# A change to a kernel

A Trainium2 kernel in Tile. Each change is traced through the code before it is run; then its result is given, and at the end why.

## The inputs

From the reference program:

~~~python
D_MODEL = 1024
BATCH = 1
SEQ = 1024
DEPTH = 2
GRID_W = 64
CTX_LEN = 256
CHUNK = 64
ROPE_THETA = 10000.0
RET_HEADS = 4
RET_DH = 64
RET_W = RET_HEADS * RET_DH
GLA_HEADS = 4
GLA_DK = 48
GLA_DV = 96
GLA_KW = GLA_HEADS * GLA_DK
GLA_VW = GLA_HEADS * GLA_DV
GLA_RANK = 16
GLA_TAU = 16.0
RWKV_HEADS = 6
RWKV_DH = 64
RWKV_W = RWKV_HEADS * RWKV_DH
RWKV_W_RANK = 64
RWKV_A_RANK = 64
RWKV_G_RANK = 128
MIX_W = RET_W + GLA_VW + RWKV_W
RET_COLS = (RET_W, RET_W, RET_W, RET_W)
GLA_COLS = (GLA_KW, GLA_KW, GLA_VW, GLA_VW, GLA_RANK, GLA_RANK)
RWKV_COLS = (RWKV_W, RWKV_W, RWKV_W, RWKV_W_RANK, RWKV_W_RANK, RWKV_A_RANK, RWKV_G_RANK)
RET_IN = 4 * RET_W
GLA_IN = 2 * GLA_KW + 2 * GLA_VW + 2 * GLA_RANK
RWKV_IN = 3 * RWKV_W + 2 * RWKV_W_RANK + RWKV_A_RANK + RWKV_G_RANK
IN_W = RET_IN + GLA_IN + RWKV_IN
FFN_HIDDEN = -(-8 * D_MODEL // (3 * 256)) * 256
kernel_name = "hybrid_retnet_gla_rwkv7_prefix_dit_block"
_first_inputs = setup_inputs
~~~

The reference program's inputs, by name, type and shape:

~~~text
x: float32 [1, 1024, 1024]
c: float32 [1, 1024]
ctx: float32 [1, 256, 1024]
c_ctx: float32 [1024]
w_mod: float32 [2, 1024, 6144]
b_mod: float32 [2, 6144]
norm_mix_pre: float32 [2, 1024]
norm_mix_post: float32 [2, 1024]
norm_ffn_pre: float32 [2, 1024]
norm_ffn_post: float32 [2, 1024]
w_in: float32 [2, 1024, 3680]
ret_norm: float32 [2, 256]
gla_wa2_f: float32 [2, 16, 192]
gla_ba_f: float32 [2, 192]
gla_wa2_b: float32 [2, 16, 192]
gla_ba_b: float32 [2, 192]
gla_norm: float32 [2, 96]
rw_conv: float32 [2, 3, 1472]
rw_w0_f: float32 [2, 384]
rw_w2_f: float32 [2, 64, 384]
rw_w0_b: float32 [2, 384]
rw_w2_b: float32 [2, 64, 384]
rw_a0: float32 [2, 384]
rw_a2: float32 [2, 64, 384]
rw_g2: float32 [2, 128, 384]
rw_k_k: float32 [2, 384]
rw_k_a: float32 [2, 384]
rw_r_k: float32 [2, 6, 64]
rw_ln_w: float32 [2, 384]
rw_ln_b: float32 [2, 384]
w_out: float32 [2, 1024, 1024]
w_ffn_gate: float32 [2, 1024, 2816]
w_ffn_up: float32 [2, 1024, 2816]
w_ffn_down: float32 [2, 2816, 1024]
~~~

## The kernel

This version passes the check below. Parts that the changes do not touch are left out, as marked.

~~~python
import numpy as np
import concourse.bass as bass
import concourse.tile as tile
from concourse import mybir
F32 = mybir.dt.float32
F32R = mybir.dt.float32r
BF16 = mybir.dt.bfloat16
I32 = mybir.dt.int32
AF = mybir.ActivationFunctionType
ALU = mybir.AluOpType
AX = mybir.AxisListType
PSUM = bass.MemoryType.PSUM
DRAM = bass.MemoryType.DRAM
D = 1024
KT = 8
CTX = 256
SEQ = 1024
TOK = CTX + SEQ
DEPTH = 2
FFN = 2816
HT = FFN // 128
IN_W = 3680
from itertools import chain
EV = 1
XB = 1
HG = 500
WR = 1
WM = 2
MB = 24
HI = 0
OF = 1
GR = 1.1
GB = 4
RB = 2
NB1 = 1
SR = 0
SK = 1
GA = 0
DT = 40
DU = 4
HT_ = 2000
TR = 10
TO = 10
TM = 0
MO = 1
XZ = 0
C2 = 1
NV = 2
PA = 7
NR = 2
AB = 5
HP = 5000,4500,4500
N1, N2 = 2,20
NS = 4
# ... lines 55 to 57 left out
PW = TOK + 1
BLK = [(0, 256), (256, 512), (768, 512)]
PCOL = [0, 257, 769]
VEC = [("norm_mix_pre", 8), ("norm_mix_post", 8), ("norm_ffn_pre", 8), ("norm_ffn_post", 8),
       ("rw_a0", 3), ("rw_k_k", 3), ("rw_k_a", 3), ("rw_r_k", 3), ("rw_ln_w", 3), ("rw_ln_b", 3),
       ("rw_w0_f", 3), ("rw_w0_b", 3), ("b_mod", 48)]
NVEC = sum(k for _, k in VEC)
def rw_where(u):
    ns = [(0, 1), (1, 0)][u // 2] if u < 4 else (u // 2, 11 - u // 2)
    return [(ns[0], u % 2), (ns[1], 1 - u % 2)]
def blk_of(i):
    if i < 2:
        return 0, 128 * i
    if i < 6:
        return 1, 128 * (i - 2)
    return 2, 128 * (i - 6)
def pcol(n):
    return 128 * n + (1 if n >= 2 else 0)
def host_constants():
# ... lines 77 to 124 left out
    c["gdiag"] = np.tile(2.0 * np.eye(64), (2, 1)).astype(f)
# ... lines 126 to 155 left out
class Kern:
    def __init__(self, nc, tc, I, out):
        self.nc, self.tc, self.I, self.out = nc, tc, I, out
        self.uid = 0
        self.table, self.tabled = None, []
        self.modT = {}
    def nm(self, s):
        self.uid += 1
        return f"{s}_{self.uid}"
    def pool(self, name, side=None, bufs=1, space=None):
        kw = dict(name=self.nm(name), bufs=bufs)
        if space is not None:
            kw["space"] = space
        else:
            kw["side"] = side
        if space != DRAM:
            kw["reuse_waits"] = "tile"
        g = self.tc.tile_pool(**kw)
        p = g.__enter__()
        return g, p
    def t(self, p, shape, tag, dt=F32, bufs=1):
        return p.tile(shape, dt, tag=tag, name=self.nm(tag), bufs=bufs)
    def pd(self):
        return self.psd.tile([128, 512], F32, tag="d", name=self.nm("pd"), bufs=self.nd)
    def pm(self):
        return self.psum.tile([128, 512], F32, tag="m", name=self.nm("pm"), bufs=self.banks[1])
    def pn(self):
        return (self.psum if self.banks[1] else self.psr).tile([128, 512], F32, tag="n", name=self.nm("pn"), bufs=self.banks[2])
    def pt(self, tag, bufs):
        return self.psum.tile([128, 512], F32, tag=tag, name=self.nm("p" + tag), bufs=bufs)
    def pr(self, tag, bufs):
        return self.psr.tile([128, 512], F32, tag=tag, name=self.nm("r" + tag), bufs=bufs)
    def open_psum(self, *banks):
        self.banks = (0, *banks)
        self.gpsum, self.psum = self.pool("psum", space=PSUM)
    def open_psd(self, nd=3):
        self.nd = nd
        self.gpsd, self.psd = self.pool("psd", space=PSUM)
        self.pd()
    TABLES = {AF.Exp: "natural_log_exp_and_others", AF.Ln: "natural_log_exp_and_others",
              AF.Tanh: "sigmoid_and_others", AF.Sigmoid: "sigmoid_and_others", AF.Silu: "silu_and_others"}
    def after(self, later, earlier):
        self.tc.add_manual_dep(
            later.ins, earlier.ins.name,
            mybir.DependencyInfo(mybir.DependencyClass.NoSync, mybir.DependencyReason.DATA), reason="table")
    def act(self, out, in_, f, bias=0.0, scale=1.0):
        tb = self.TABLES.get(f)
        if tb is not None and tb != self.table:
            ld = self.nc.scalar.preload_act_table_set(tb)
            for i in self.tabled:
                self.after(ld, i)
            self.table, self.tabled, self.load = tb, [], ld
        if isinstance(bias, str):
            bias = self.bias[bias][: out.shape[0]]
        i = self.nc.scalar.activation(out, in_, f, bias=bias, scale=scale)
        if tb is not None:
            self.after(i, self.load)
            self.tabled.append(i)
        return i
    def mm(self, out, l, r, start=True, stop=True, skip=False):
        return self.nc.tensor.matmul(out, l, r, start=start, stop=stop, skip_group_check=skip)
    def dma(self, out, in_):
        return self.nc.sync.dma_start(out=out, in_=in_)
    def setup(self):
        nc, I = self.nc, self.I
# ... lines 221 to 223 left out
        self.gG, self.G = self.pool("glob", side="left")
        G = self.G
        self.ident = self.t(G, [128, 128], "ident")
        self.dma(self.ident, I["ident"])
        self.ones = self.t(G, [128, 128], "ones")
        self.dma(self.ones, I["ones"])
        self.bones = self.t(G, [128, 128], "bones")
        self.dma(self.bones, I["bones"])
# ... lines 232 to 252 left out
    def vectors(self, l):
        vt = self.t(self.G, [128, NVEC + 36], f"vt{l}")
        self.dma(vt, self.I["vecs"][l])
        V, o = {}, 0
        for name, k in VEC:
            V[name] = vt[:, o:o + k]
            o += k
        V["taps"] = vt[:, o:o + 36].rearrange("p (k c) -> p k c", c=12)
        omka = self.t(self.G, [128, 3], f"omka{l}")
        self.nc.vector.tensor_scalar(omka, V["rw_k_a"], -1.0, 1.0, op0=ALU.mult, op1=ALU.add)
        V["omka"] = omka
        return V
    def silu_c(self):
        self.sc = self.t(self.G, [128, KT, 2], "silc")
        self.dma(self.sc, self.I["cc"])
        self.act(self.sc, self.sc, AF.Silu)
    def mod(self, l, V, p, parts, bufs):
        nc, I = self.nc, self.I
        if l not in self.modT:
            self.modT[l] = self.t(self.G, [128, 48, 2], f"modT{l}")
        mt = self.modT[l]
        for m in parts:
            ps = self.pn()
            for kt in range(KT):
                for hf in range(2):
                    w = self.t(p, [128, 512], "wmod", bufs=bufs)
                    self.dma(w, I["w_mod"][l, 128 * kt:128 * kt + 128, 1024 * m + 512 * hf:1024 * m + 512 * hf + 512])
                    for g in range(2):
                        q = 2 * hf + g
                        self.mm(ps[32 * q:32 * q + 2, 0:256], self.sc[:, kt, :], w[:, 256 * g:256 * g + 256],
                                start=(kt == 0), stop=(kt == KT - 1))
            row = self.t(p, [128, 256], "mrow", bufs=1)
            nc.vector.memset(row, 0.0)
            for g in range(4):
                nc.scalar.copy(row[32 * g:32 * g + 2, :], ps[32 * g:32 * g + 2, 0:256])
            pt = self.pn()
            for q in range(2):
                nc.tensor.transpose(pt[:, 128 * q:128 * q + 128], row[:, 128 * q:128 * q + 128], self.ident)
            bm = V["b_mod"][:, 8 * m:8 * m + 8].rearrange("p (g q) -> p g q", q=2)
            for s in range(2):
                nc.vector.tensor_tensor(
                    mt[:, 8 * m:8 * m + 8, s].rearrange("p (g q) -> p g q", q=2),
                    pt[:, 0:256].rearrange("p (q g r) -> p g q r", g=4, r=32)[:, :, :, s], bm, op=ALU.add)
    def mod_gain(self, l, V, part_scale, gname, add_one):
        nc = self.nc
        o = self.t(self.G, [128, KT, 2], f"gain{l}_{part_scale}")
        mt = self.modT[l][:, 8 * part_scale:8 * part_scale + 8, :]
        g = V[gname]
        for s in range(2):
            if add_one:
                nc.vector.scalar_tensor_tensor(o[:, :, s], mt[:, :, s], 1.0, g, op0=ALU.add, op1=ALU.mult)
            else:
                nc.vector.tensor_tensor(o[:, :, s], mt[:, :, s], g, op=ALU.mult)
        return o
    def rstd(self, x, b, dst, pe=False):
        nc = self.nc
        n = BLK[b][1]
        ps = self.pn()
        if pe:
            for kt in range(KT):
                sq = self.t(self.N, [128, 512], ("nsq", "nacc", "nacc2")[kt % 3], bufs=1)[:, :n]
                self.act(sq, x[:, kt, :], AF.Square)
                self.mm(ps[:, :n], self.ones, sq, start=kt == 0, stop=kt == KT - 1)
        else:
            acc = self.t(self.N, [128, 512], "nacc", bufs=1)[:, :n]
            acc2 = self.t(self.N, [128, 512], "nacc2", bufs=1)[:, :n]
            for kt in range(KT):
                if kt < 2:
                    self.act(acc2 if kt else acc, x[:, kt, :], AF.Square)
                    continue
                sq = self.t(self.N, [128, 512], "nsq", bufs=1)[:, :n]
                self.act(sq, x[:, kt, :], AF.Square)
                if kt % 2 == 0:
                    nc.vector.tensor_tensor(acc, acc, sq, op=ALU.add)
                else:
                    nc.gpsimd.tensor_tensor(acc2, acc2, sq, op=ALU.add)
            nc.vector.tensor_tensor(acc, acc, acc2, op=ALU.add)
            self.mm(ps[:, :n], self.ones, acc)
        self.act(dst, ps[:, :n], AF.Ln, bias="e6", scale=1.0 / D)
        self.act(dst, dst, AF.Exp, scale=-0.5)
    def split_norm(self, x, b, A, B, s, xh, xl, pe=False):
        nc = self.nc
        n = BLK[b][1]
        rs = self.t(self.N, [128, 512], "nrs", bufs=1)[:, :n]
        self.rstd(x, b, rs, pe)
        for kt in range(KT):
            v = self.t(self.N, [128, 512], "nv", bufs=NV)[:, :n]
            (nc.gpsimd if kt % 3 == 2 else nc.vector).tensor_tensor(v, x[:, kt, :], rs, op=ALU.mult)
            self.act(v, v, AF.Identity, bias=B[:, kt, s:s + 1], scale=A[:, kt, s:s + 1])
            nc.vector.tensor_copy(xh[:, kt, :], v)
            e = nc.gpsimd if kt % 2 else nc.vector
            e.tensor_tensor(xl[:, kt, :], v, xh[:, kt, :].bitcast(F32), op=ALU.subtract)
    def norm_here(self, x, b, A, B, s):
        n = BLK[b][1]
        rs = self.t(self.N, [128, 512], "nrs", bufs=1)[:, :n]
        self.rstd(x, b, rs)
        for kt in range(KT):
            (self.nc.gpsimd if kt % 3 == 2 else self.nc.vector).tensor_tensor(x[:, kt, :], x[:, kt, :], rs, op=ALU.mult)
            self.act(x[:, kt, :], x[:, kt, :], AF.Identity, bias=B[:, kt, s:s + 1], scale=A[:, kt, s:s + 1])
    def resid(self, f, b, gp, s, xsrc, xdst, pe=False, px=None):
        nc = self.nc
# ... lines 354 to 358 left out
        for kt in range(KT):
# ... lines 360 to 365 left out
    def xn_tiles(self, blocks):
        xh, xl = {}, {}
        for b in blocks:
            A = self.A2 if b == 2 else self.A01
            xh[b] = self.t(A, [128, KT, BLK[b][1]], f"xh{b}", F32R)
            xl[b] = self.t(A, [128, KT, BLK[b][1]], f"xl{b}", F32R)
        return xh, xl
    def weights(self, p, segs, width):
        nc = self.nc
        nk = 4 if width == 256 else KT
        bufs = 3 if width == 256 else 2
        wh, wl = ([self.t(p, [128, nk, width], f"{x}{width}", F32R, bufs=bufs) for _ in range(KT // nk)] for x in ("whi", "wlo"))
        kr = 4 if width == 256 else KT
        for h in range(width // 128):
            parts = [(max(o, 128 * h), min(o + s.shape[1], 128 * h + 128), o, s) for o, s in segs]
            parts = [x for x in parts if x[0] < x[1]]
            w = slice(128 * h, 128 * h + 128)
            for k0 in range(0, KT, kr):
                raw = self.t(p, [128, kr, 128], "wraw", bufs=2)
                if sum(b - a for a, b, _, _ in parts) < 128:
                    nc.gpsimd.memset(raw, 0.0)
                for a, b, o, s in parts:
                    self.dma(raw[:, :, a - 128 * h:b - 128 * h],
                             s[128 * k0:128 * (k0 + kr), a - o:b - o].rearrange("(k p) c -> p k c", p=128))
# ... lines 390 to 394 left out
    def evac(self, o, ps):
        (self.nc.vector.tensor_copy if EV else self.nc.scalar.copy)(o, ps)
    def dense_cm(self, ps, wh, wl, xh, xl, c0=0):
        for kt in range(KT):
            a, c = wh[kt][:, c0:c0 + 128], wl[kt][:, c0:c0 + 128]
            self.mm(ps, a, xh[:, kt, :], start=(kt == 0), stop=False)
            self.mm(ps, a, xl[:, kt, :], start=False, stop=False)
            self.mm(ps, c, xh[:, kt, :], start=False, stop=(kt == KT - 1))
    def dense_tm(self, ps, wh, wl, xh, xl):
        for kt in range(KT):
            self.mm(ps, xh[:, kt, :], wh[kt], start=(kt == 0), stop=False)
            self.mm(ps, xh[:, kt, :], wl[kt], start=False, stop=False)
            self.mm(ps, xl[:, kt, :], wh[kt], start=False, stop=(kt == KT - 1))
    def rwkv_in(self, l, V, W1, xh, xl, ctx_out):
        nc, I = self.nc, self.I
# ... lines 410 to 413 left out
        for tag, n, bufs in (("u", PW + 2, 2), ("keep", PW + 1, 1), ("c", PW, 4), ("tt", PW, 3), ("lgst", 512, 1), ("vt", 512, 1)):
            self.t(p, [128, n], tag, bufs=bufs)
        def run(gen, k):
            for _ in range(k):
                next(gen, None)
        w_in = I["w_in"][l]
        a2 = self.t(p, [64, 384], "a2")
# ... lines 421 to 432 left out
        NB = [(0, 512), (512, 512), (1024, 257)]
        def col(ct, wh, wl, c0, full, rows=128):
# ... lines 435 to 439 left out
            for b in range(3):
                if b == 0 and not full:
                    nc.gpsimd.memset(u[:, 1:257], 0.0)
                    continue
                n = BLK[b][1]
                ps = self.pd()
                self.dense_cm(ps[:, :n], wh, wl, xh[b], xl[b], c0)
                nc.scalar.copy(u[:rows, PCOL[b] + 1:PCOL[b] + 1 + n], ps[:rows, :n])
# ... lines 448 to 452 left out
            R = slice(0, rows)
            tp = V["taps"]
            self.act(c[R], u[R, 1:PW + 1], AF.Copy, scale=tp[R, 1, ct:ct + 1])
            nc.vector.scalar_tensor_tensor(c[R], u[R, 0:PW], tp[R, 0, ct:ct + 1], c[R], op0=ALU.mult, op1=ALU.add)
            nc.vector.scalar_tensor_tensor(c[R], u[R, 2:PW + 2], tp[R, 2, ct:ct + 1], c[R], op0=ALU.mult, op1=ALU.add)
            return c
        def seg(o, c, w):
            return (o, w_in[:, c:c + w])
        def zeros():
            if l:
                return
            zero = self.t(p, [128, PW], "a", bufs=AB)[:, 0:96]
            nc.gpsimd.memset(zero, 0.0)
            for im in self.XE:
                self.dma(im, zero.unsqueeze(1).to_broadcast([128, 24, 96]))
# ... lines 468 to 471 left out
        def wcol(i):
            if i % 2 == 0:
                segs = []
                for k in range(2):
                    c, w = cols[i + k]
                    segs.append(seg(128 * k, RW0 + c, w))
                    if w < 128:
                        segs.append(seg(128 * k + w, GLA0 + 1152, 32))
                pair[i // 2] = self.weights(W1, segs, 256)
            return (*pair[i // 2], 128 * (i % 2))
# ... lines 482 to 519 left out
        for j in range(3):
# ... lines 521 to 531 left out
            self.act(rn, rn, AF.Ln)
            self.act(rn, rn, AF.Exp, scale=-0.5)
            nc.vector.tensor_tensor(kk, kk, rn, op=ALU.mult)
            self.rw_row(l, 9 + j, kk)
# ... lines 536 to 542 left out
        for j in range(3):
            run(inv, 3)
            rc = col(3 + j, *wcol(6 + 2 * j), ctx_out)
            self.rw_row(l, j, rc)
            run(inv, 4)
# ... lines 548 to 573 left out
        run(inv, 100)
        g.__exit__(None, None, None)
    def rw_heads(self, t, e):
        return t.rearrange("p (j e) x -> p e j x", e=2)[:, e]
    def rw_masked(self, o, ps, m):
        self.nc.vector.tensor_tensor(o, ps, m.unsqueeze(1).to_broadcast([m.shape[0], 3, 64]), op=ALU.mult)
    def rw_P(self, p):
        P = self.t(p, [128, 2, 3, 66], "P")
        self.nc.gpsimd.memset(P[:, 0, :, 0:1], 1.0)
        self.nc.gpsimd.memset(P[:, 1, :, 65:66], 1.0)
        return P
    def rw_row(self, l, i, t, back=False):
        for c0, c1, o in ((0, 4, 0), (4, 20, pcol(2))):
            m = self.OPS[l][:, c0:c1, i, :]
            x = t[:, o:o + 64 * (c1 - c0)].rearrange("p (c x) -> p c x", x=64)
            self.dma(*((x, m) if back else (m, x)))
    def rw_load(self, l, P, X, u):
# ... lines 591 to 594 left out
        for d, (n, c) in enumerate(rw_where(u)):
# ... lines 596 to 602 left out
            cu, kk, kka = (X[:, d, o - lo:o - lo + 3] for o in ((12, 6, 9) if d else (6, 9, 12)))
            self.act(P[:, d, :, 1:65], cu, AF.Exp, scale=-half)
            self.act(cu, cu, AF.Exp, scale=half)
            r.append((cu, kk, kka))
        return r
    def rw_decayed(self, dst, ops, P):
        for d in range(2):
            self.nc.vector.tensor_tensor(dst[:, d, :, 0:64], ops[d][1], P[:, d, :, 2 * d:2 * d + 64], op=ALU.mult)
    def rw_inverses(self, l, p):
        nc = self.nc
        P = self.rw_P(p)
        for u in range(20):
            bi, w = u // 4, slice(6 * (u % 4), 6 * (u % 4) + 6)
            X = self.t(p, [128, PW], "a", bufs=AB)[:, 0:1152].rearrange("p (d i x) -> p d i x", d=2, x=64)
            ops = self.rw_load(l, P, X, u)
            T = self.t(p, [128, PW], "a", bufs=AB)
            M = T[:, 0:768].rearrange("p (d j x) -> p d j x", d=2, j=3)
            A = T[:, 768:1152].rearrange("p (h x) -> p h x", h=6)
# ... lines 621 to 623 left out
            for e in range(2):
                R = slice(64 * e, 64 * e + 64)
                ps = self.pn()
                for j in range(3):
                    for d in range(2):
# ... lines 629 to 632 left out
            if u % 4 == 3:
                self.rw_inverse(l, bi)
            yield
    def rw_inverse(self, l, bi):
        nc, p = self.nc, self.inv
        L = self.t(p, [96, 1024], "L")
# ... lines 639 to 651 left out
        LT = self.t(p, [96, 1024], "LT")
        LT3 = LT.rearrange("q (s t) -> q s t", t=32)
        eng.tensor_copy(LT3, L.rearrange("q (s t) -> q t s", t=32))
        for g, src, col in ((0, L3, 0), (1, L3, 32), (2, LT3, 0), (3, LT3, 32), (0, LT3, 64), (3, L3, 64)):
            self.dma(self.XE[bi][32 * g:32 * g + 32, :, col:col + 32].rearrange("s q t -> q s t"), src[24 * g:24 * g + 24])
    def silu(self, p, o, x):
        nc = self.nc
        e = self.t(p, [128, 512 if x.shape[1] > 256 else 256], "silu", bufs=1)[:, :x.shape[1]]
        nc.vector.tensor_scalar(e, x, -80.0, None, op0=ALU.max)
        self.act(e, e, AF.Exp, scale=-1.0)
        self.act(e, e, AF.Ln, bias="one")
        self.act(e, e, AF.Exp, scale=-1.0)
        nc.vector.tensor_tensor(o, x, e, op=ALU.mult)
    def gla_in(self, l, W1, xh, xl, ctx_out):
        nc, I = self.nc, self.I
        w_in = I["w_in"][l]
        def qk(t0):
            c = GLA0 + (0 if t0 < 2 else 192)
            wh, wl = self.weights(W1, [(64 * h, w_in[:, c + 48 * h:c + 48 * h + 48]) for h in range(4)], 256)
            for t in (t0, t0 + 1):
                for b in range(3):
                    if b == 0 and t < 2 and not ctx_out:
                        continue
                    n0, n = BLK[b]
                    ps = self.pd()
                    self.dense_cm(ps[:, :n], wh, wl, xh[b], xl[b], 128 * (t % 2))
                    for o in range(0, n, 256):
                        st = self.t(self.st, [128, 256], "st", bufs=6)
                        if t < 2:
                            self.act(st, ps[:, o:o + 256], AF.Copy, scale=48.0 ** -0.5)
                        else:
                            nc.scalar.copy(st, ps[:, o:o + 256])
                        self.dma(self.QK[l][:, t, n0 + o:n0 + o + 256], st)
                    yield n / 100
        def vg(m):
            wh, wl = self.weights(W1, [(0, w_in[:, GLA0 + 384 + 256 * m:GLA0 + 640 + 256 * m])], 256)
            for i in range(10):
                b, o = blk_of(i)
                if i < 2 and m == 2 and not ctx_out:
                    continue
                ps = self.pd()
                self.dense_tm(ps[:, :256], wh, wl, xh[b][:, :, o:o + 128], xl[b][:, :, o:o + 128])
                st = self.t(self.st, [128, 256], "st", bufs=6)
                v = 256 if m == 0 else (128 if m == 1 else 0)
                self.evac(st, ps[:, :256])
                if v < 256:
                    self.silu(self.st, st[:, v:], st[:, v:])
                self.dma(self.VG[l][128 * i:128 * i + 128, 256 * m:256 * m + 256], st)
                yield 2.56
        yield from qk(2)
        yield from vg(0)
        yield from vg(1)
        yield 0
        yield from qk(0)
        yield from vg(2)
    def ret_in(self, l, W1, xh, xl, ctx_out):
        nc, I = self.nc, self.I
        w_in = I["w_in"][l]
        for m in (1, 2, 0, 3):
            wh, wl = self.weights(W1, [(0, w_in[:, 256 * m:256 * m + 256])], 256)
            for i in range(10):
                b, o = blk_of(i)
                if i < 2 and m in (0, 3) and not ctx_out:
                    continue
                ps = self.pd()
                self.dense_tm(ps[:, :256], wh, wl, xh[b][:, :, o:o + 128], xl[b][:, :, o:o + 128])
                st = self.t(self.st, [128, 256], "st", bufs=6)
                self.evac(st, ps[:, :256])
                if m == 3:
                    self.silu(self.st, st, st)
                self.dma(self.UR[l][128 * i:128 * i + 128, 256 * m:256 * m + 256], st)
                yield 2.56
    def ret(self, l, ctx_out, p):
        nc, I = self.nc, self.I
        dec = self.t(p, [128, 4, 128], "rdec")
        self.dma(dec, I["rdec"])
        kd = self.t(p, [128, 2, 4], "rkd")
        self.dma(kd, I["rkd"])
        qd = self.t(p, [128, 2, 2, 128], "rqd")
        self.dma(qd, I["rqd"])
        cd = self.t(p, [128, 2, 2], "rcd")
        self.dma(cd, I["rcd"])
        rope = self.t(p, [128, 8, 2, 2, 16], "rope")
        self.dma(rope, I["rope"])
        rn = self.t(p, [128, 256], "rnorm")
        self.dma(rn, I["ret_norm"][l].partition_broadcast(128))
        Sf = [self.t(p, [128, 128], f"Sf{i}") for i in range(2)]
        QZ = [self.t(p, [128, 2, 2, 128], f"rqz{i}") for i in range(2)]
        for qz in QZ:
            nc.gpsimd.memset(qz, 0.0)
        def rot(dst, src, n):
# ... lines 743 to 755 left out
        def khat(d, n, k):
            kh = self.t(p, [128, 256], "khat", bufs=2)
            (nc.gpsimd if OF & 8 else nc.vector).tensor_tensor(kh.rearrange("p (h x) -> p h x", h=4), k.rearrange("p (h x) -> p h x", h=4),
                                    kd[:, d, :].unsqueeze(2).to_broadcast([128, 4, 64]), op=ALU.mult)
            return kh
        def upd(d, new, old, kh, v):
            ps = self.pr("r", RB)
            for h in range(4):
                e, t = h % 2, h // 2
                self.mm(ps[64 * e:64 * e + 64, 64 * t:64 * t + 64], kh[:, 64 * h:64 * h + 64], v[:, 64 * h:64 * h + 64])
            if old is None:
                nc.vector.tensor_copy(new, ps[:, 0:128])
                return
            for t in range(2):
                nc.vector.scalar_tensor_tensor(new[:, 64 * t:64 * t + 64], old[:, 64 * t:64 * t + 64],
                                               cd[:, d, t:t + 1], ps[:, 64 * t:64 * t + 64], op0=ALU.mult, op1=ALU.add)
        order = [1, 0] + list(range(9, 1, -1))
        prev = None
        for n in order:
# ... lines 775 to 784 left out
            if nx < 10:
# ... lines 786 to 788 left out
                prev = new
            yield 2
        S = [None]
        B = {}
        def front(n):
# ... lines 794 to 797 left out
            kh = khat(0, n, k) if n < 9 else None
            if not (ctx_out or n >= 2):
                B[n] = v, kh
                return
# ... lines 802 to 824 left out
        def back(n):
            v, kh = B[n][:2]
            out = len(B[n]) > 2
            if out:
                gt, kT, qz, qx = B[n][2:]
                psc = self.pr("r", RB)
                for t in range(2):
                    self.mm(psc[:, 256 * t:256 * t + 256], kT[:, t, :], qz[:, t].rearrange("p e i -> p (e i)"))
                sc = self.t(p, [128, 4, 128], "sc", bufs=2)
                nc.vector.tensor_tensor(sc, psc.rearrange("p (a b) -> p a b", b=128), dec, op=ALU.mult)
                po = self.pr("r", RB)
                hasf, hasb = S[0] is not None, n != 1
                if hasb:
                    sb = self.t(p, [128, 128], "Sl", bufs=2)
                    self.dma(sb, self.SR[l][n])
                for h in range(4):
                    e, t = h % 2, h // 2
                    o = po[:, 64 * h:64 * h + 64]
                    self.mm(o, sc[:, h, :], v[:, 64 * h:64 * h + 64], stop=not (hasf or hasb))
                    if hasf:
                        self.mm(o, qx[:, 0, t, e, :], S[0][:, 64 * t:64 * t + 64],
                                start=False, stop=not hasb)
                    if hasb:
                        self.mm(o, qx[:, 1, t, e, :], sb[:, 64 * t:64 * t + 64],
                                start=False, stop=True)
            if n < 9:
                new = Sf[n % 2]
                upd(0, new, S[0], kh, v)
                S[0] = new
            if not out:
                return
            mu = self.t(p, [128, 4], "mu", bufs=2)
# ... lines 857 to 865 left out
            nc.vector.tensor_reduce(va, sq.rearrange("p (h x) -> p h x", h=4), axis=AX.X, op=ALU.add)
            self.act(va, va, AF.Ln, bias="e5", scale=1.0 / 64)
            self.act(va, va, AF.Exp, scale=-0.5)
            nc.vector.tensor_tensor(y3, y3, va.unsqueeze(2).to_broadcast([128, 4, 64]), op=ALU.mult)
            nc.gpsimd.tensor_tensor(gt, gt, rn, op=ALU.mult)
# ... lines 871 to 885 left out
    def gla_consts(self, l, p, d0):
        nc, I = self.nc, self.I
        uout = self.t(p, [128, 130], "guout")
        self.dma(uout, I["guout"][:, d0])
        wa2 = self.t(p, [49, 256], "wa2")
        self.dma(wa2, I["gwa"][l])
        return dict(uout=uout, wa2=wa2)
    def gla_logsig(self, p, ps):
        nc = self.nc
        n = ps.shape[1]
        z = self.t(p, [128, n], "gz", bufs=2)
        e = self.t(p, [128, n], "ge", bufs=1)
        self.act(e, ps, AF.Abs)
        self.act(e, e, AF.Exp, scale=-1.0)
        self.act(e, e, AF.Ln, bias="one")
        nc.vector.scalar_tensor_tensor(z, ps, 0.0, e, op0=ALU.min, op1=ALU.subtract)
        return z
    def gla_lr(self, l, p, n, nb=2):
        lr = self.t(p, [49, 128], "glr", bufs=nb)
        self.nc.gpsimd.memset(lr, 1.0)
        for d in range(2):
            self.dma(lr[32 * d:32 * d + 16, :], self.LRG[l][16 * d:16 * d + 16, 128 * n:128 * n + 128])
        return lr
    def gla_upd(self, new, old, dcol, khT, v, r, ps):
        nc = self.nc
        for h in range(4):
            e, t = h % 2, h // 2
            self.mm(ps[64 * e:64 * e + 64, 96 * t:96 * t + 96], khT[64 * r:64 * r + 64, 64 * h:64 * h + 64],
                    v[64 * r:64 * r + 64, 96 * h:96 * h + 96])
        if old is None:
            nc.scalar.copy(new, ps[:, 0:192])
            return
        for t in range(2):
            nc.vector.scalar_tensor_tensor(new[:, 96 * t:96 * t + 96], old[:, 96 * t:96 * t + 96], dcol[:, t, 0:1],
                                           ps[:, 96 * t:96 * t + 96], op0=ALU.mult, op1=ALU.add)
    def gla_khT(self, p, kh, pt, nb=2):
        for t in range(2):
            self.nc.tensor.transpose(pt[:, 128 * t:128 * t + 128], kh[:, t, :], self.ident)
        o = self.t(p, [128, 256], "gkhT", bufs=nb)
        self.nc.scalar.copy(o, pt[:, 0:256])
        return o
    def gla_state(self, l, p, C, d, n, bank, nb=2):
# ... lines 928 to 933 left out
        ps = bank()
        self.mm(ps[:, 0:256], lr[32 * d:32 * d + 17, :], C["wa2"][32 * d:32 * d + 17, :])
        la = self.gla_logsig(p, ps[:, 0:256])
        ps = bank()
        for t in range(2):
            self.mm(ps[:, 130 * t:130 * t + 130], la[:, 128 * t:128 * t + 128], C["uout"])
        E = self.t(p, [128, 2, 130], "gE", bufs=1)
# ... lines 941 to 943 left out
    def gla_back(self, l, p):
        C = self.gla_consts(l, p, 1)
        def bank():
            return self.pd()
        order = [3, 2, 1, 0] + list(range(19, 3, -1))
        prev = None
        for n in [1, 0] + list(range(9, 1, -1)):
            with self.tc.high_priority(offset=HG):
                khT, E, v = self.gla_state(l, p, C, 1, n, bank, 1)
                for r in (1, 0):
                    c = 2 * n + r
                    nx = order.index(c) + 1
                    if nx < 20:
                        new = self.t(p, [128, 192], "gSb", bufs=2)
                        self.gla_upd(new, prev, E[:, :, 128 + r:129 + r], khT, v, r, bank())
                        prev = new
                        self.dma(self.SB[l][order[nx]], new)
            yield 2
    def gla(self, l, ctx_out, p):
        nc, I = self.nc, self.I
# ... lines 964 to 971 left out
        C = self.gla_consts(l, p, 0)
        wa2 = C["wa2"]
        Sf = [self.t(p, [128, 192], f"gSf{i}") for i in range(2)]
        QZ = [self.t(p, [128, 2, 2, 128], f"gqz{i}") for i in range(2)]
        for qz in QZ:
            nc.gpsimd.memset(qz, 0.0)
        def early():
            return self.pt("g1", GB)
        def late():
            return self.pt("g2", 1)
        S = [None, 0]
        B = {}
        def update(dcol, khT, v, r, bank):
            new = Sf[S[1]]
            self.gla_upd(new, S[0], dcol, khT, v, r, bank)
            S[0] = new
            S[1] ^= 1
# ... lines 989 to 1008 left out
        def scores(n):
# ... lines 1010 to 1014 left out
            for t in range(2):
                EX, QT = {}, {}
# ... lines 1017 to 1116 left out
    def rwkv(self, l, V, ctx_out):
# ... lines 1118 to 1120 left out
        SD = [self.t(p, [128, 2, 3, 128], f"SD{i}") for i in range(2)]
        for x in SD:
            nc.gpsimd.memset(x, 0.0)
        P = self.rw_P(p)
        S = [None]
        NB = 2
        D = range(2)
        heads, masked, where = self.rw_heads, self.rw_masked, rw_where
        def pre(u):
            out = ctx_out or u >= 4
            lo = 0 if out else 3
            X = self.t(p, [128, 2, 15, 64], "X", bufs=XB)[:, :, lo:15]
            ops = self.rw_load(l, P, X, u)
            AR = self.t(p, [128, 2, 3, 128], "AR", bufs=NB)
            BK = self.t(p, [128, 2, 3, 128], "BK", bufs=2)
            PC = self.t(p, [128, 2, 3], "PC", bufs=NB)
# ... lines 1137 to 1143 left out
            SAV = self.t(p, [128, 2, 384], "SAV", bufs=NB)
            for d, (n, c) in enumerate(where(u)):
                self.dma(SAV[64 - 64 * d:128 - 64 * d, d, :], self.VT[l][128 * n + 64 * c:128 * n + 64 * c + 64])
            XE = self.t(p, [128, 6, 128], "XE", bufs=NB)
# ... lines 1148 to 1150 left out
            W = self.t(p, [128, 6, 32], "Wc")
# ... lines 1152 to 1163 left out
            SA = self.t(p, [128, 6, 64], "SA", bufs=NB)
            SR = self.t(p, [128, 2, 6, 64], "SR", bufs=NB) if out else None
            n = 128 if out else 64
            for e in range(2):
                R = slice(64 * e, 64 * e + 64)
# ... lines 1169 to 1191 left out
            BKT = self.t(p, [128, 2, 384], "BKT", bufs=NB)
# ... lines 1193 to 1198 left out
        def step(u, B):
            old = S[0]
            AR, SA, SR, BKT, SAV, PC, XE = (B[x] for x in ("AR", "SA", "SR", "BKT", "SAV", "PC", "XE"))
            T = [slice(64 * d, 64 * d + 64) for d in D]
            O = [slice(64 - 64 * d, 128 - 64 * d) for d in D]
# ... lines 1204 to 1256 left out
        def hp(k):
            return self.tc.high_priority(offset=HP[k])
# ... lines 1259 to 1261 left out
        for u in range(20):
# ... lines 1263 to 1267 left out
            yield
    def rwkv_out(self, l, V, ctx_out, p):
        nc = self.nc
        for n in ([0, 1] if ctx_out else []) + [5, 6, 4, 7, 3, 8, 2, 9]:
            c0 = pcol(n)
            gb = self.t(p, [128, 2, 3, 128], "fgb")
            self.dma(gb, self.GB[l].rearrange("p (a j) t -> p a j t", a=2)[:, :, :, c0:c0 + 128])
            ox = self.t(p, [128, 2, 384], "Ox")
            for d in range(2):
                self.dma(ox[:, d], self.OT[l][d, n])
            o = self.t(p, [128, 384], "fo", bufs=2)
            ov = o.rearrange("p (h x) -> p h x", h=6)
            nc.gpsimd.tensor_tensor(o, ox[:, 0], ox[:, 1], op=ALU.add)
            mu = self.t(p, [128, 6], "fmu", bufs=2)
            nc.vector.tensor_reduce(mu, ov, axis=AX.X, op=ALU.add)
            nc.vector.tensor_scalar(mu, mu, 1.0 / 64, None, op0=ALU.mult)
            nc.vector.tensor_tensor(ov, ov, mu.unsqueeze(2).to_broadcast([128, 6, 64]), op=ALU.subtract)
            sq = self.t(p, [128, 384], "fsq")
            self.act(sq, o, AF.Square)
            va = self.t(p, [128, 6], "fva", bufs=2)
            nc.vector.tensor_reduce(va, sq.rearrange("p (h x) -> p h x", h=6), axis=AX.X, op=ALU.add)
            self.act(va, va, AF.Ln, bias="e645", scale=1.0 / 64)
            self.act(va, va, AF.Exp, scale=-0.5)
            nc.vector.tensor_tensor(ov, ov, va.unsqueeze(2).to_broadcast([128, 6, 64]), op=ALU.mult)
            ps = self.pn()
            for j in range(3):
                nc.tensor.transpose(ps[:, 128 * j:128 * j + 128], o[:, 128 * j:128 * j + 128], self.ident)
            y = self.t(p, [128, 3, 128], "fy", bufs=2)
            for j in range(3):
                if OF & 32:
                    self.act(y[:, j], ps[:, 128 * j:128 * j + 128], AF.Copy, scale=V["rw_ln_w"][:, j:j + 1])
                    continue
                nc.vector.scalar_tensor_tensor(y[:, j], ps[:, 128 * j:128 * j + 128], V["rw_ln_w"][:, j:j + 1], gb[:, 1, j],
                                               op0=ALU.mult, op1=ALU.add)
            if OF & 32:
                nc.gpsimd.tensor_tensor(y, y, gb[:, 1], op=ALU.add)
            nc.gpsimd.tensor_tensor(y, y, gb[:, 0], op=ALU.mult)
            self.dma(self.YT[l][:, 5:8, 128 * n:128 * n + 128], y)
            yield
    def y_load(self, l, b, f, p):
        nc = self.nc
        t0, n = BLK[b]
        yh, yl = (self.t(p, [128, KT, n], f"y{x}{b}", F32R) for x in "hl")
        for k0, k1 in ((0, 2), (5, 8), (2, 5)):
            self.dma(f[:, k0:k1, :], self.YT[l][:, k0:k1, t0:t0 + n])
            for kt in range(k0, k1):
                nc.scalar.copy(yh[:, kt, :], f[:, kt, :])
                (nc.gpsimd if kt % 2 else nc.vector).tensor_tensor(
                    yl[:, kt, :], f[:, kt, :], yh[:, kt, :].bitcast(F32), op=ALU.subtract)
        return yh, yl
    def raw(self, p, src):
        r = self.t(p, [128, 2048], "raw", bufs=2)
        self.dma(r, src)
        return r
    def slot(self, p, src, e):
        hi = self.t(p, [128, 512], "shi", F32R, bufs=NS)
        lo = self.t(p, [128, 512], "slo", F32R, bufs=NS)
        self.nc.scalar.copy(hi, src)
        e.tensor_tensor(lo, src, hi.bitcast(F32), op=ALU.subtract)
        return hi, lo
    def mm3(self, ps, w, c0, xh, xl, start, stop, skip=False):
        a, c = w[0][:, c0:c0 + 128], w[1][:, c0:c0 + 128]
        self.mm(ps, a, xh, start, False, skip)
        self.mm(ps, a, xl, False, False, skip)
        self.mm(ps, c, xh, False, stop, skip)
    def w_out(self, l, p, bs, f, bank, py):
        y = {b: self.y_load(l, b, f[b], py) for b in bs}
        for m2 in range(KT // 2):
            raw = self.raw(p, self.I["wo"][l, m2])
            for m in range(2):
                w = [self.slot(p, raw[:, 1024 * m + 512 * k:1024 * m + 512 * k + 512], self.nc.gpsimd) for k in range(2)]
                for b in bs:
                    ps = bank()[:, :BLK[b][1]]
                    for kt in range(KT):
                        self.mm3(ps, w[kt // 4], 128 * (kt % 4), y[b][0][:, kt, :], y[b][1][:, kt, :], kt == 0, kt == KT - 1)
                    self.nc.scalar.copy(f[b][:, 2 * m2 + m, :], ps)
            yield
    def f_tiles(self, p, bs):
        return {b: self.t(p, [128, KT, BLK[b][1]], f"f{b}") for b in bs}
    PRODUCTS = ("11", "S2", "S3", "S1", "12", "22", "S4")
# ... lines 1348 to 1351 left out
        def split(name, kt, src, e):
            h, lo = xc[name]
            nc.scalar.copy(h[:, kt, :], src)
            e.tensor_tensor(lo[:, kt, :], src, h[:, kt, :].bitcast(F32), op=ALU.subtract)
        for kt in range(4):
            split("11", kt, T[0][:, kt, :], g if kt % 2 else v)
        for kt in range(4):
# ... lines 1359 to 1366 left out
    def operands_late(self, xc, T):
        for i, name in enumerate(("22", "S4")):
            h, lo = xc[name]
            for kt in range(4):
                x = T[1][:, kt + 4 - 4 * i, :]
                self.nc.scalar.copy(h[:, kt, :], x)
                self.nc.vector.tensor_tensor(lo[:, kt, :], x, h[:, kt, :].bitcast(F32), op=ALU.subtract)
    def xc_tiles(self, p, names, n, i):
        return {x: tuple(self.t(p, [128, 4, n], f"{x}{k}{i}", F32R) for k in "hl") for x in names}
    def quad(self, W, S, raw, xcs, out):
# ... lines 1377 to 1379 left out
        B = raw.rearrange("p (k c x) -> p k c x", k=2, c=2)
        o = out.rearrange("p c (g t x) -> p c t g x", g=ng, t=2)
        def diff(a, b):
            t = self.t(W, [128, 512], "tw", bufs=3)
            v.tensor_tensor(t, a, b, op=ALU.subtract)
            return t
        def prod(bank, name, src, e, first=True):
            w = self.slot(W, src, e)
            for i, xc in enumerate(xcs):
                h, lo = xc[name]
                for kt in range(4):
                    self.mm3(bank[:, i * n:i * n + n], w, 128 * kt, h[:, kt, :], lo[:, kt, :],
                             first and i == 0 and kt == 0, i == ng - 1 and kt == 3, not first)
        def u(tag):
            return self.t(S, [128, ng * n], tag, bufs=2)
        def r(x):
            return x.rearrange("p (g x) -> p g x", g=ng)
        pa, pb, pc, pd = (self.pd()[:, :ng * n] for _ in range(4))
# ... lines 1398 to 1418 left out
    def gate(self, S, g, n):
        nc = self.nc
        e = self.t(S, [128, 2, n], "e")
        nc.vector.tensor_scalar(e, g, -80.0, None, op0=ALU.max)
        self.act(e, e, AF.Exp, scale=-1.0)
        self.act(e, e, AF.Ln, bias="one")
        self.act(e, e, AF.Exp, scale=-1.0)
        nc.vector.tensor_tensor(g, g, e, op=ALU.mult)
    def hidden(self, l, W, S, j, xcs, t0):
        n = len(xcs) * 2 * xcs[0]["11"][0].shape[2]
        o = []
        for i in range(2):
            raw = self.raw(W, self.I["wgu"][l, j, i])
            x = self.t(S, [128, 2, n], "gu"[i])
            self.quad(W, S, raw, xcs, x)
            if i == 0:
                self.gate(S, x, n)
            o.append(x)
        self.nc.vector.tensor_tensor(o[1], o[1], o[0], op=ALU.mult)
        self.dma(self.H[l][:, 2 * j:2 * j + 2, t0:t0 + n], o[1])
# ... lines 1439 to 1459 left out
    def ffn(self, l, f, gp1, A2, B2, gp2, A1n, B1n):
        nc, I = self.nc, self.I
# ... lines 1462 to 1468 left out
        def res(b, px):
            self.resid(f[b], b, gp1, 1 if b == 0 else 0, xsrc, self.XD[1], px=px)
        def norm(b):
            self.norm_here(f[b], b, A2, B2, 1 if b == 0 else 0)
        def over(*gs):
            for g in gs:
                g.__exit__(None, None, None)
        if not last:
            gXO, XO = self.pool("XO", side=self.a)
            next(wo)
            res(0, XO)
            norm(0)
# ... lines 1481 to 1484 left out
            for _ in wo:
                pass
            over(gY)
            T = [f[1], f[2]]
# ... lines 1489 to 1509 left out
        else:
            gX, X = {}, {}
            xc = []
            for b in (1, 2):
                gXO, XO = self.pool("XO", side=self.a)
                if b == 1:
                    next(wo)
                res(b, XO)
                over(gXO)
# ... lines 1519 to 1521 left out
                T = [f[b][:, :, 256 * k:256 * k + 256] for k in range(2)]
                self.operands(xc[-1], X[b], T)
                self.operands_late(xc[-1], T)
                if b == 1:
                    for _ in wo:
                        pass
                    over(gY, self.gF01)
                    gS, S = self.pool("S", side=self.o)
# ... lines 1530 to 1545 left out
        for bs in [(1,), (2,) if last else (0, 2)]:
# ... lines 1547 to 1572 left out
            for b in bs:
                s = 1 if b == 0 else 0
                self.resid(facc[b], b, gp2, s, self.XD[1], self.out if last else self.XD[0], b != 1)
                if not last:
                    h, lo = self.xn_tiles([b])
                    nh.update(h)
# ... lines 1579 to 1588 left out
    def layer_vecs(self, l):
        V = self.V[l]
        A1 = self.mod_gain(l, V, 1, "norm_mix_pre", True)
        B1 = self.modT[l][:, 0:8, :]
        return A1, B1
    def run(self):
# ... lines 1595 to 1609 left out
        for b in range(3):
            self.split_norm(f[b], b, A1, B1, 1 if b == 0 else 0, xh[b], xl[b], True)
        g0.__exit__(None, None, None)
        gF.__exit__(None, None, None)
        self.gN.__exit__(None, None, None)
        for l in range(DEPTH):
            V = self.V[l]
            ctx_out = l < DEPTH - 1
            self.a, self.o = ("left", "right") if l % 2 else ("right", "left")
            gW1, W1 = self.pool("W1", side=self.a)
            self.rwkv_in(l, V, W1, xh, xl, ctx_out)
            self.gpsum.__exit__(None, None, None)
            gpsr, self.psr = self.pool("psr", space=PSUM)
            gst, self.st = self.pool("st", side=self.a)
            rw = self.rwkv(l, V, ctx_out)
            next(rw)
            ggb, gbk = self.pool("gbk", side=self.a)
            def run(gen, budget=1e9):
                while budget > 0:
                    c = next(gen, None)
                    if c is None or (c == 0 and budget < 1e8):
                        return
                    budget -= c
            gi = self.gla_in(l, W1, xh, xl, ctx_out)
            ri = self.ret_in(l, W1, xh, xl, ctx_out)
            gb = self.gla_back(l, gbk)
            for k in range(20):
                next(rw)
                if k < N1:
                    run(gi, 77 / N1)
                if k == N1 - 1:
                    for c in gi:
                        if GA and c == 0:
                            break
                if N1 <= k < N2:
                    run(chain(gi, ri), DT / (N2 - N1))
                    run(gb, GR)
            for _ in rw:
                pass
            self.grw.__exit__(None, None, None)
            gpsr.__exit__(None, None, None)
            self.banks = (0, 0, 1)
            gpsr, self.psr = self.pool("psr", space=PSUM)
            gf, pf = self.pool("rwout", side=self.o)
            gX, X = self.pool("X", side=self.o)
            rt = self.ret(l, ctx_out, X)
            ro = self.rwkv_out(l, V, ctx_out, pf)
            todo = [(l, m) for m in (2, 3, 4, 5)] + ([(1, 0), (1, 1)] if ctx_out else [])
            def mods(k):
                while k and todo:
                    ll, m = todo.pop(0)
                    self.mod(ll, self.V[ll], pmod, [m], 4)
                    k -= 1
            run(gb)
            for k in range(10):
                run(chain(gi, ri), DU)
                with self.tc.high_priority(offset=HT_):
                    if k < TR:
                        next(rt)
                    if k < TO:
                        next(ro, None)
            for _ in chain(gi, ri):
                pass
            ggb.__exit__(None, None, None)
            gst.__exit__(None, None, None)
            self.ginv.__exit__(None, None, None)
            gW1.__exit__(None, None, None)
            self.gA2.__exit__(None, None, None)
            self.gA01.__exit__(None, None, None)
            gpsr.__exit__(None, None, None)
            self.gpsd.__exit__(None, None, None)
            self.open_psum(0, 1)
            gpsr, self.psr = self.pool("psr", space=PSUM)
            gm, pmod = self.pool("pmod", side=self.o)
            gl, pg = self.pool("gla", side=self.a)
            gla = self.gla(l, ctx_out, pg)
            for k in range(PA):
                next(gla)
                for _ in range(NR):
                    next(rt, None)
                next(ro, None)
                mods(1)
            for g in (rt, ro):
                for _ in g:
                    pass
            mods(9)
            gpsr.__exit__(None, None, None)
            gpsr, self.psr = self.pool("psr", space=PSUM)
            gm.__exit__(None, None, None)
            gX.__exit__(None, None, None)
            gf.__exit__(None, None, None)
            self.gN, self.N = self.pool("N", side=self.o)
            if not ctx_out:
                self.gF2, self.F2 = self.pool("F2", side=self.o)
                f2 = self.f_tiles(self.F2, [2])
            self.gF01, self.F01 = self.pool("F01", side=self.o)
            gY, Y = self.pool("Y", side=self.o)
            gWo, Wo = self.pool("Wo", side=self.o)
            bs = (1, 0) if ctx_out else (1,)
            f = self.f_tiles(self.F01, bs)
            gp1 = self.mod_gain(l, V, 2, "norm_mix_post", False)
            A2 = self.mod_gain(l, V, 4, "norm_ffn_pre", True)
            B2 = self.modT[l][:, 24:32, :]
            wo = self.w_out(l, Wo, bs, f, lambda: self.pr('w', 2), Y)
            for _ in range(10 - PA):
                next(gla)
                for _ in range(WR):
                    next(wo, None)
            for _ in wo:
                pass
            gWo.__exit__(None, None, None)
            gY.__exit__(None, None, None)
            if ctx_out:
                self.gF2, self.F2 = self.pool("F2", side=self.o)
                f2 = self.f_tiles(self.F2, [2])
            f.update(f2)
            gl.__exit__(None, None, None)
            gpsr.__exit__(None, None, None)
            self.gpsum.__exit__(None, None, None)
            self.open_psd(4)
            self.open_psum(3, 1)
            gp2 = self.mod_gain(l, V, 5, "norm_ffn_post", False)
            A1n, B1n = self.layer_vecs(l + 1) if ctx_out else (None, None)
            xh, xl = self.ffn(l, f, gp1, A2, B2, gp2, A1n, B1n)
        self.gG.__exit__(None, None, None)
        self.gdram.__exit__(None, None, None)
        self.gpsum.__exit__(None, None, None)
        self.gpsd.__exit__(None, None, None)
_INS = ["w_mod", "w_in", "ret_norm", "gla_norm", "rw_w2_f", "rw_w2_b",
        "rw_a2", "rw_g2"]
# ... lines 1740 to 1769 left out
def kernel(**inputs):
# ... lines 1771 to 1773 left out
    arrays, I = {}, {}
    named = lay_out(inputs)
    named.update(host_constants())
    for name, a in named.items():
        arrays[f"in_{name}"] = a
        I[name] = nc.dram_tensor(f"in_{name}", a.shape, mybir.dt.from_np(a.dtype), kind="ExternalInput").ap()
    out = nc.dram_tensor("out_x", (128, KT, SEQ), F32, kind="ExternalOutput").ap()
# ... lines 1781 to 1785 left out
~~~

## The check

Each version is built for the chip and then run in the instruction-level simulator with its race detector on. The run must end, and the outputs must be finite and agree with the reference within bounds. A version can fail by a data race, a semaphore race, a deadlock, NaN or inf, wrong values, a read of memory that it has not written, or a refusal by the build. The simulator fills memory that was never written with NaN and refuses most reads of bytes that still belong to an earlier tile. Tile gives a tile its slot at its first write; tiles of one tag take their slots in the order in which the code first writes them, while other ready work may be reordered; a deadlock over slots is found when the kernel is built.

## Change 1, to the kernel above

~~~diff
--- before.py
+++ after.py
@@ -293,6 +293,31 @@
                 nc.vector.tensor_tensor(
                     mt[:, 8 * m:8 * m + 8, s].rearrange("p (g q) -> p g q", q=2),
                     pt[:, 0:256].rearrange("p (q g r) -> p g q r", g=4, r=32)[:, :, :, s], bm, op=ALU.add)
+    def mod_wide(self, l, V, p, parts):
+        nc, I = self.nc, self.I
+        if l not in self.modT:
+            self.modT[l] = self.t(self.G, [128, 48, 2], f"modT{l}")
+        mt = self.modT[l]
+        for m in parts:
+            for hf in range(2):
+                acc = self.t(p, [128, 2, 512], "macc")
+                for kt in range(KT):
+                    w = self.t(p, [128, 512], "wmod", bufs=2)
+                    c = 1024 * m + 512 * hf
+                    self.dma(w, I["w_mod"][l, 128 * kt:128 * kt + 128, c:c + 512])
+                    v = (w, self.t(p, [128, 512], "mprod")) if kt else None
+                    for s in (1, 0):
+                        self.act(acc[:, s] if kt == 0 else v[s], w, AF.Copy, scale=self.sc[:, kt, s:s + 1])
+                        if kt:
+                            nc.gpsimd.tensor_tensor(acc[:, s], acc[:, s], v[s], op=ALU.add)
+                    yield
+                ps = self.pd()
+                for s in range(2):
+                    for j in range(4):
+                        self.mm(ps[:, 4 * s + j:4 * s + j + 1], acc[:, s, 128 * j:128 * j + 128], self.ones[:, 0:1])
+                o = 8 * m + 4 * hf
+                for s in range(2):
+                    nc.vector.tensor_tensor(mt[:, o:o + 4, s], ps[:, 4 * s:4 * s + 4], V["b_mod"][:, o:o + 4], op=ALU.add)
     def mod_gain(self, l, V, part_scale, gname, add_one):
         nc = self.nc
         o = self.t(self.G, [128, KT, 2], f"gain{l}_{part_scale}")
@@ -676,7 +701,7 @@
                     ps = self.pd()
                     self.dense_cm(ps[:, :n], wh, wl, xh[b], xl[b], 128 * (t % 2))
                     for o in range(0, n, 256):
-                        st = self.t(self.st, [128, 256], "st", bufs=6)
+                        st = self.t(self.st, [128, 256], "st", bufs=4)
                         if t < 2:
                             self.act(st, ps[:, o:o + 256], AF.Copy, scale=48.0 ** -0.5)
                         else:
@@ -691,7 +716,7 @@
                     continue
                 ps = self.pd()
                 self.dense_tm(ps[:, :256], wh, wl, xh[b][:, :, o:o + 128], xl[b][:, :, o:o + 128])
-                st = self.t(self.st, [128, 256], "st", bufs=6)
+                st = self.t(self.st, [128, 256], "st", bufs=4)
                 v = 256 if m == 0 else (128 if m == 1 else 0)
                 self.evac(st, ps[:, :256])
                 if v < 256:
@@ -715,7 +740,7 @@
                     continue
                 ps = self.pd()
                 self.dense_tm(ps[:, :256], wh, wl, xh[b][:, :, o:o + 128], xl[b][:, :, o:o + 128])
-                st = self.t(self.st, [128, 256], "st", bufs=6)
+                st = self.t(self.st, [128, 256], "st", bufs=4)
                 self.evac(st, ps[:, :256])
                 if m == 3:
                     self.silu(self.st, st, st)
@@ -1633,6 +1658,8 @@
             gi = self.gla_in(l, W1, xh, xl, ctx_out)
             ri = self.ret_in(l, W1, xh, xl, ctx_out)
             gb = self.gla_back(l, gbk)
+            gmw, pmw = self.pool("pmw", side=self.a)
+            mw = self.mod_wide(l, V, pmw, (2, 3, 4, 5))
             for k in range(20):
                 next(rw)
                 if k < N1:
@@ -1644,8 +1671,12 @@
                 if N1 <= k < N2:
                     run(chain(gi, ri), DT / (N2 - N1))
                     run(gb, GR)
-            for _ in rw:
-                pass
+                for _ in range(4):
+                    next(mw, None)
+            for g in (rw, mw):
+                for _ in g:
+                    pass
+            gmw.__exit__(None, None, None)
             self.grw.__exit__(None, None, None)
             gpsr.__exit__(None, None, None)
             self.banks = (0, 0, 1)
@@ -1654,7 +1685,7 @@
             gX, X = self.pool("X", side=self.o)
             rt = self.ret(l, ctx_out, X)
             ro = self.rwkv_out(l, V, ctx_out, pf)
-            todo = [(l, m) for m in (2, 3, 4, 5)] + ([(1, 0), (1, 1)] if ctx_out else [])
+            todo = [(1, 0), (1, 1)] if ctx_out else []
             def mods(k):
                 while k and todo:
                     ll, m = todo.pop(0)
~~~

### Trace

1. The diff, hunk by hunk.
 - New generator `mod_wide`: tiles `macc` (4 KiB per partition, one slot), `wmod` (2 KiB, two slots), `mprod` (2 KiB, one slot), and one `pd()` bank per half. It writes `modT[l]`.
 - Three hunks change `st` from `bufs=6` to `bufs=4`, in `qk`, `vg` and `ret_in`.
 - In the layer loop, pool `pmw` opens on `self.a` after `gbk`, and `mw` covers parts 2 to 5.
 - `next(mw, None)` runs four times per k; then rw and mw are drained and `gmw` exits.
 - `todo` loses the four parts of this layer.

2. Does the generator finish? There are 4 parts × 2 halves × 8 kt = 64 yields. The loop offers 20 × 4 = 80 calls, so the 65th call, at k=16, runs the tail of the last half and ends. `next(mw, None)` then returns None harmlessly. Calls 1 to 8 issue kt 0 to 7 of m=2, hf=0; call 9 issues its matmuls and bias add, then kt=0 of hf=1. All parts 2 to 5 are issued before `gmw.__exit__`.

3. Does the in-place scaling destroy w early? For kt=0 both `act` calls read w and write `acc[:, 1]` and `acc[:, 0]`; w is intact. For kt=1, `v = (w, mprod)`. Order `(1, 0)`: s=1 writes mprod = w·sc[:,1,1] and Pool adds it to `acc[:, 1]`. Then s=0 writes w = w·sc[:,1,0] over itself, and Pool adds w to `acc[:, 0]`. The read for s=1 precedes the overwrite in program order, and Tile tracks the write-after-read on w. The order `(1, 0)` is what closes it; kt=7 repeats kt=1.

4. Are the sums right? After kt=7, acc[p,s,c] = Σ_kt W[128kt+p, c]·sc[p,kt,s]. The matmul with lhsT `acc[:, s, 128j:128j+128]` and rhs `self.ones[:, 0:1]` sums over p, giving output partition q the value for column 1024m+512hf+128j+q. `rstd` scales a sum made with `self.ones` by 1/D, so its entries act as 1. The answer is the full dot product.

5. Does the layout match the old one? Old: `row` holds column 1024m+256g+128q+p at partition 32g+s, and the transpose and rearrange put it at mt column 8m+2g+q. That is 8m plus the column's 128-block. New: o+j = 8m+4hf+j, the same block. For m=5, hf=1, j=3 both give 47, the last of 48. The bias slice `V["b_mod"][:, o:o+4]` uses the same index. Closed by arithmetic.

6. Do eight single-column groups in one bank hurt each other? Each has `start=True, stop=True`, so each clears the bank's written bits and writes its own column 4s+j. The Trainium skill's PSUM page states that only bits are cleared, not data, and none of these groups accumulates later. Columns 0 to 7 therefore survive. The VectorE adds read columns 0:4 and 4:8, after the matmuls through Tile's tracking of that tile; different live tiles have different banks.

7. Operands. `AF.Copy` with a `[P,1]` scale appears in `col`'s printed line; Copy is not in `TABLES`, so no table load or order edge appears. Pool's operands `acc` and `v[s]` are SBUF only. The matmul takes fp32 on both sides, output [128,1] fp32 in PSUM. The VectorE add has one PSUM input and one SBUF input, writing SBUF. Each obeys its engine's memory rules.

8. Who writes the inputs? `self.sc` comes from `silu_c` in the glob pool, and `B1 = self.modT[l][:, 0:8, :]` needs it before any layer, though the prelude of `run` is left out. `modT[0]` exists there or is created by the new guard; `modT[1]` comes from `todo`'s (1, 0) in layer 0. First readers of parts 2 to 5 are `mod_gain(l, V, 2, ...)`, `mod_gain(l, V, 4, ...)` and `B2`, all issued after the drain. Nothing reads ahead of its writer.

9. Can slots lock up? `macc` has one slot: hf=1's first act waits for the eight matmuls on the old acc. Those need a `pd()` bank, whose earlier holders are `gla_in`, `ret_in` and `gla_back` tiles, each evacuated by its own copies. Those copies need nothing from `pmw`. In the other direction, a later `gla_back` bank waits behind mod's ps, which needs w loads and Pool adds only; no member needs that later bank. `mprod` frees after Pool's add, before the next kt's act writes it. `high_priority` in `gla_back` cannot reverse the order within tag `d`. No cycle is found.

10. Does `st` with four slots suffice? `qk` uses at most two per block with n=512, each written and sent out by DMA. No producer holds more than one while asking for another that depends on it. Reduced depth costs time only.

11. Pool nesting. `pmw` opens last on `self.a` and exits before `ggb`, `gst` and `gW1`. `grw` exits while `ggb` is open in both versions, which fits it standing on the other side. The psd pool is closed only after the ten-step `rt`/`ro` loop, so `pd()` is open for all of mw.

12. Space. Growth: 4+4+2 = 10 KiB, minus 2 KiB from `st`, so 8 KiB net. Printed holders then: xh/xl 48+32 KiB, W1 24+4 KiB, rwkv about 55 KiB, L and LT 8 KiB, st 5 KiB, gbk near 11 KiB, plus glob. With `pmw` this is near 200 KiB against about 208 KiB usable, but `step`, `setup`, `gla_state` and `rw_inverse` hide tiles. The total cannot be formed, and this remains the main doubt.

13. `todo` is empty in layer 1. `mods(1)` and `mods(9)` stop at `while k and todo`; `pmod` opens and closes with no tile. What the builder does with an empty pool is not shown, and no verdict is built on it.

14. Weighing. Arithmetic, layout, operands and order all hold. The riskiest new access is the in-place `act` on w, closed by `for s in (1, 0)` with Tile's dependency on w. The residual risk is a refusal for SBUF space. Forecast: the version should pass.

Verdict before the run: it passes the check (chance of passing: 79 in 100).

### Result

The version passed the check. It also gave the right result on a Trainium2 chip.

## Why change 1 passed

A near version was refused by the build:

~~~text
ValueError: I-4003: Engine Pool is invalid for TensorScalarPtr instruction. Must be DVE. A scalar_tensor_tensor runs only on the Vector engine (DVE), and the compiler refuses the program. Use nc.vector.scalar_tensor_tensor
  line 1814, in kernel: Kern(nc, tc, I, out).run()
  line 1676, in run: next(mw, None)
  line 313, in mod_wide: nc.gpsimd.scalar_tensor_tensor(acc[:, s], w, x, acc[:, s], op0=ALU.mult, op1=ALU.add)
~~~

From that version to this one:

~~~diff
--- before.py
+++ after.py
@@ -306,12 +306,11 @@
                     c = 1024 * m + 512 * hf
                     self.dma(w, I["w_mod"][l, 128 * kt:128 * kt + 128, c:c + 512])
-                    for s in range(2):
-                        x = self.sc[:, kt, s:s + 1]
-                        if kt == 0:
-                            nc.gpsimd.tensor_scalar(acc[:, s], w, x, None, op0=ALU.mult)
-                        else:
-                            nc.gpsimd.scalar_tensor_tensor(acc[:, s], w, x, acc[:, s], op0=ALU.mult, op1=ALU.add)
+                    v = (w, self.t(p, [128, 512], "mprod")) if kt else None
+                    for s in (1, 0):
+                        self.act(acc[:, s] if kt == 0 else v[s], w, AF.Copy, scale=self.sc[:, kt, s:s + 1])
+                        if kt:
+                            nc.gpsimd.tensor_tensor(acc[:, s], acc[:, s], v[s], op=ALU.add)
                     yield
-                ps = self.pn()
+                ps = self.pd()
                 for s in range(2):
                     for j in range(4):
@@ -703,5 +702,5 @@
                     self.dense_cm(ps[:, :n], wh, wl, xh[b], xl[b], 128 * (t % 2))
                     for o in range(0, n, 256):
-                        st = self.t(self.st, [128, 256], "st", bufs=6)
+                        st = self.t(self.st, [128, 256], "st", bufs=4)
                         if t < 2:
                             self.act(st, ps[:, o:o + 256], AF.Copy, scale=48.0 ** -0.5)
@@ -718,5 +717,5 @@
                 ps = self.pd()
                 self.dense_tm(ps[:, :256], wh, wl, xh[b][:, :, o:o + 128], xl[b][:, :, o:o + 128])
-                st = self.t(self.st, [128, 256], "st", bufs=6)
+                st = self.t(self.st, [128, 256], "st", bufs=4)
                 v = 256 if m == 0 else (128 if m == 1 else 0)
                 self.evac(st, ps[:, :256])
@@ -742,5 +741,5 @@
                 ps = self.pd()
                 self.dense_tm(ps[:, :256], wh, wl, xh[b][:, :, o:o + 128], xl[b][:, :, o:o + 128])
-                st = self.t(self.st, [128, 256], "st", bufs=6)
+                st = self.t(self.st, [128, 256], "st", bufs=4)
                 self.evac(st, ps[:, :256])
                 if m == 3:
~~~

The place most easily broken was the multiply-accumulate on the Pool engine. The near version wrote it as `nc.gpsimd.scalar_tensor_tensor(acc[:, s], w, x, acc[:, s], op0=ALU.mult, op1=ALU.add)`, and the build refused: "Engine Pool is invalid for TensorScalarPtr instruction. Must be DVE". The deciding rule comes from the message: a `scalar_tensor_tensor` runs only on the Vector engine.

This version splits it. ScalarE does the multiply, `self.act(acc[:, s] if kt == 0 else v[s], w, AF.Copy, scale=self.sc[:, kt, s:s + 1])`, and Pool keeps only `nc.gpsimd.tensor_tensor(acc[:, s], acc[:, s], v[s], op=ALU.add)`, with SBUF operands. The passing kernel already issues both forms, in `col` and in `rstd`, and its printed `scalar_tensor_tensor` calls all go to `nc.vector`.

The split needs products, and `v = (w, mprod)` puts one of them over `w`. `for s in (1, 0)` keeps that right: s=1 reads `w` into `mprod` first, and s=0 then scales `w` in place. The reversed order was not run; by the code it would scale an already scaled `w`. The eight matmul columns of one bank are each complete, so clearing written bits loses no data, as the PSUM skill page states.

The trace in hindsight. Step 3 decided most: it closed the overwrite of `w` by the order `(1, 0)`. Steps 4 to 6 closed sum, layout and bank. Step 9 is false in two details. Mod's `ps` does not need "w loads and Pool adds only": its sums also need ScalarE's `self.act` writes to `acc` and `v[s]`. The earlier holders of `pd()` banks also include the tiles of `col` in `rwkv_in`. Neither closes a cycle, since those writes and `col`'s copies wait for no later bank. Recounted: 64 yields, end on call 65 at k=16; 4+4+2 KiB less 2 KiB gives 8 KiB; last block 47. Step 7 checked memories and dtypes of the operands, yet never asked whether Pool may run the instruction at all, which is what the near version failed on. Step 8 omits `mod_gain(l, V, 5, ...)`, the first reader of part 5; it too is issued after the drain. Step 12 rested on left-out tiles and step 13 on unshown builder behaviour; the pass settles both doubts: the space fits, and the empty `pmod` in layer 1 is accepted. Step 4 took `ones` from its use in `rstd`.

To carry over. When arithmetic moves to Pool, check for each instruction that the engine accepts that operation, beside its operands' memories; when a fused operation is then split and a product is written over its own input, check that every other read of that input comes first.
